# A change to a kernel

A Trainium2 kernel in raw Bass. Each change is traced through the code before it is run; then its result is given, and at the end why.

## The inputs

From the reference program:

~~~python
D_MODEL = 2048
BATCH = 1
SEQ = 256
DEPTH = 1
CHUNK = 64
Q_BLOCK = 128
SB_HEADS = 8
SB_HEAD_DIM = 128
SB_WIDTH = SB_HEADS * SB_HEAD_DIM
SGU_GROUPS = 8
SGU_GROUP_DIM = 128
SGU_WIDTH = SGU_GROUPS * SGU_GROUP_DIM
SGU_LEN = 128
D_FF = 4 * D_MODEL
IN_COLS = 3 * SB_WIDTH + 2 * SGU_WIDTH + 2 * D_MODEL
EPS = 1e-6
GRID_W = 64
CTX_LEN = 256
D_MIX = D_MODEL
HEAD_DIM = 128
NA_WIDTH = D_MIX // 2
NA_HEADS = NA_WIDTH // HEAD_DIM
NA_KH = 8
NA_KW = 16
FN_WIDTH = D_MIX // 4
FN_GROUPS = 4
FN_GROUP_DIM = FN_WIDTH // FN_GROUPS
HY_WIDTH = D_MIX - NA_WIDTH - FN_WIDTH
HY_ORDER = 2
HY_BANDS = 16
HY_EMB = 1 + 2 * HY_BANDS
HY_FILTER_HIDDEN = 64
HY_FAST_DECAY = 0.3
HY_SLOW_DECAY = 1.5
HY_TARGET = 1e-2
HY_MIN_DECAY = math.log(HY_TARGET) / HY_SLOW_DECAY
HY_MAX_DECAY = math.log(HY_TARGET) / HY_FAST_DECAY
CONV_W = 3
D_FF_2 = 11 * D_MODEL // 4
D_IN = 3 * NA_WIDTH + FN_WIDTH + (HY_ORDER + 1) * HY_WIDTH
N_MOD = 6
_drawn_inputs = setup_inputs
def setup_inputs(seed=0):
    out = dict(first_inputs(seed))
    for name, value in second_inputs(seed + 1).items():
        if name != "x":
            out[name + "_2"] = value
    return out
def setup_inputs(seed=0):
    import zlib
    import numpy as np
    out = dict(_drawn_inputs(seed))
    spreads = {}
    factors = {'g_q': 7.911,
     'g_k': 7.71,
     'sgu_ln_g': 3.755,
     'sgu_ln_b': 8.0,
     'b_spatial': 3.613,
     'ada_b_2': 3.287,
     'norm1_g_2': 8.0,
     'norm2_g_2': 8.0,
     'na_rpb_2': 64.0,
     'hy_conv_b_2': 33.996,
     'hy_b1_2': 8.0,
     'hy_b2_2': 8.0,
     'hy_freq_2': 8.0,
     'hy_bias_2': 8.0,
     'mix_norm_g_2': 29.558,
     'ffn_conv_b_2': 23.864,
     'final_norm_g_2': 7.538}
    for name, (base, spread) in spreads.items():
        noise = np.random.default_rng([zlib.crc32(name.encode()), seed]).standard_normal(out[name].shape)
        drawn = base * np.exp(spread * noise) if base else spread * noise
        out[name] = jnp.asarray(drawn.astype(out[name].dtype))
    for name, factor in factors.items():
        out[name] = (out[name] * factor).astype(out[name].dtype)
    return out
~~~

## The kernel

This version passes the check below. Parts that the changes do not touch are left out, as marked.

~~~python
import math
import numpy as np
import concourse.bass as bass
from concourse import mybir
from contextlib import ExitStack
P = 128
T = 256
TT = T // P
D = 2048
KC = D // P
NB = 512
FT = NB // P
SLOTS = 4
HEADS = 8
DH = 128
CHUNK = 64
GRID_W, NA_KH, NA_KW = 64, 8, 16
ROWS = T // GRID_W
FNG = 4
HW = 512
HT = HW // P
D_FF1, D_FF2 = 8192, 5632
STEPS1, STEPS2 = D_FF1 // NB, D_FF2 // NB
N_MOD = 6
EPS = 1e-6
NEG = -1e30
SCALE = DH ** -0.5
L2 = 2 * T
COLS = {}
# ... lines 30 to 35 left out
NCOLS = _n
STEP1, STEP2 = 2 * SLOTS, 3 * SLOTS
C_GATE = 10 * SLOTS
C_OAB = C_GATE + 8 * SLOTS
# ... lines 40 to 44 left out
C_IN2 = C_FF1_TAIL + 3 * SLOTS
C_OUT2 = C_IN2 + 10 * SLOTS
C_FF2 = C_OUT2 + 4 * SLOTS
C_FF2_STEPS = C_FF2 + 2 * SLOTS
FF2_ITERS = (STEPS2 - 3) // 2
C_END = C_FF2 + STEP2 * STEPS2
Q_GATE, Q_OAB, Q_OUT1, Q_FF1 = 10, 18, 22, 26
Q_FF1_TAIL = Q_FF1 + 1 + 5 * (STEPS1 - 2)
Q_IN2 = Q_FF1_TAIL + 9
Q_OUT2 = Q_IN2 + 10
Q_FF2 = Q_OUT2 + 4
Q_END = Q_FF2 + 6 * STEPS2
T_ADA, S_ADA, ADA_AT = 4, 12, [0, 1, 3, 4, 6, 7, 9, 10]
ADA_GATE = 8
ADA_GROUPS = N_MOD * KC // FT
ADA_TAIL = [n * 11 // 16 for n in range(16)]
IN1_COLS = [0, 512, 1024, 1536, 2048, 2560, 4096, 4608, 3072, 3584]
GATE_COL = 5120
IN2_COLS = [1024, 1536, 2048, 2560, 0, 512, 3072, 3584, 4096, 4608]
T_QK, T_ATT, S_ATT, T_LN, T_SGU = 6, 22, 5, 34, 44
T_BIAS, T_ATT2 = 17, 24
E_NORM1, E_OAB, E_OUT1, E_NORM2, E_CTX, E_NORM3, E_OUT2, E_NORM4 = range(8)
WINDOWS = [E_NORM1, E_NORM2, E_NORM3, E_NORM4]
def column_bank(a):
    return 4 if a.i is None and a.base == 6 else 6
class Place:
    def __init__(self, base, i=None, per=0):
        self.base, self.i, self.per = base, i, per
    def plus(self, n):
        return Place(self.base + n, self.i, self.per)
    def value(self, mul=1, plus=0):
        v = self.base * mul + plus
        return v if self.i is None else self.i * (self.per * mul) + v
    def turns(self, n, plus=0, mul=1):
        v = (self.base // n + plus) * mul
        return v if self.i is None else self.i * (self.per // n * mul) + v
    def since(self, n):
        return self.i is not None or self.base >= n
    @property
    def slot(self):
        return self.base % 2
class Chain:
    def __init__(self, eng, sem):
        self.eng, self.sem, self.n = eng, sem, 0
    def did(self, ins):
        ins.then_inc(self.sem, 1)
        self.n += 1
    def settle(self):
        self.eng.wait_ge(self.sem, self.n)
N_IN, N_FF1, N_CTX, N_MIX_IN, N_A, N_F, N_H, N_FF2, N_LAST = range(9)
QUARTERS = [0, 4, 8, 12, 16, 18, 19, 20, 24]
PARTS = [(0, 3), (0, 3), (0,), (0, 2, 3), (0,), (2,), (3,), (0, 3), (0, 2, 3)]
PARTS_BEFORE = [sum(len(p) for p in PARTS[:n]) for n in range(9)]
SUM_BANK = [4, 4, 4, 7, 0, 2, 4, 4, 4]
def ff1_place(j):
    return (Place(C_FF1_STEPS + STEP1 * j.base, j.i, STEP1 * j.per), Place(Q_FF1 + 1 + 5 * j.base, j.i, 5 * j.per),
            Place(ADA_GATE + j.base, j.i, j.per))
def ff2_place(j):
    return (Place(C_FF2_STEPS + STEP2 * j.base, j.i, STEP2 * j.per), Place(Q_FF2 + 2 + 6 * j.base, j.i, 6 * j.per))
def build_program(nc, d, out):
    f32, f32r = mybir.dt.float32, mybir.dt.float32r
    ALU = mybir.AluOpType
    ACT = mybir.ActivationFunctionType
    AX = mybir.AxisListType
    base = 16512
    with ExitStack() as ctx:
        def at(name, shape, offset, dt=f32):
            return nc.alloc_sbuf_tensor_at(name, shape, dt, offset=base + offset)
        def sem(name):
            return ctx.enter_context(nc.semaphore(name))
        K = 1024
        RAW = at("RAW", [P, SLOTS, FT, NB], 0)
        WH = at("WH", [P, 2, FT, NB], 32 * K, f32r)
        WL = at("WL", [P, 2, FT, NB], 48 * K, f32r)
        X = at("X", [P, KC, T], 64 * K)
        XH = at("XH", [P, KC, T], 80 * K, f32r)
        XL = at("XL", [P, KC, T], 96 * K, f32r)
        HH = at("HH", [P, 2, FT, T], 112 * K, f32r)
        HL = at("HL", [P, 2, FT, T], 120 * K, f32r)
        NT = at("NT", [P, KC, T], 112 * K)
        CON = 128 * K
        cols = at("cols", [P, NCOLS], CON)
        small = CON + 2176
        mats = at("mats", [P, 4, P], small)
        mod = at("mod", [P, N_MOD * KC, 2], small + 2048)
        rt = at("rt", [P, 2 * T], small + 2816)
        brow = at("brow", [64, 64], small + 5120)
        ctmp = at("ctmp", [P, 2, KC], small + 5120)
        csig = at("csig", [P, 2, KC], small + 5248)
        gmod = at("gmod", [P, KC], small + 5376)
        lnst = at("lnst", [P, 16], small + 5440)
        cw = at("cw", [P, 4 * FT], small + 5504)
        smx = at("smx", [P, 2, 4], small + 5568)
        epsc = at("epsc", [P, 1], small + 5632)
        AR = small + 5664
        assert 4 * NCOLS <= 2176
        ones, ident, lower, past = (mats[:, n, :] for n in range(4))
        def col(name, n=0, w=1):
            s = COLS[name][0] + n
            return cols[:, s:s + w]
        qT = at("qT", [P, HEADS, T], AR)
        kT = at("kT", [P, HEADS, T], AR + 8 * K)
        v1 = at("v1", [P, TT, 1024], AR + 16 * K)
        uT = at("uT", [P, 8, T], AR + 24 * K)
        vg = at("vg", [P, TT, 1024], AR + 32 * K)
        ga = at("ga", [P, KC, T], AR + 40 * K)
        gb = at("gb", [P, KC, T], AR + 56 * K)
        lng = at("lng", [P, 1024], AR + 40 * K)
        lnb = at("lnb", [P, 1024], AR + 44 * K)
        bsp = at("bsp", [P, 8, P], AR + 48 * K)
        wsp = at("wsp", [P, 8, P], AR + 52 * K)
        t1 = 112 * K
        sgt = at("sgt", [P, 2, 2, T], t1 + 8 * K)
        qk_sq = at("qk_sq", [P, FT, T], t1)
        zs, zneg, lk, lsg, aw = (at(n, [P, 384], t1 + 1536 * k)
                                 for k, n in enumerate(("zs", "zneg", "lk", "lsg", "aw")))
        ada1b = [at("ada1b0", [P, 2, 2, NB], AR + 64 * K),
                 at("ada1b1", [P, 2, 2, NB], AR + 32 * K)]
        ada1c = at("ada1c", [P, 2, NB], t1 + 12 * K)
        MH = at("MH", [P, KC, T], AR, f32r)
        ML = at("ML", [P, KC, T], AR + 16 * K, f32r)
        FR = at("FR", [P, FT, T], AR + 32 * K)
        FQ = at("FQ", [P, FT, T], AR + 36 * K)
        GS = at("GS", [P, FT, T], AR + 40 * K)
        CV = at("CV", [P, FT, T], AR + 44 * K)
        SQ = at("SQ", [P, KC, T], AR)
        adab = at("adab", [P, 2, 2, NB], AR + 16 * K)
        adac = at("adac", [P, 2, 2, NB], AR + 24 * K)
        CX = at("CX", [P, KC, T], AR)
        CSQ = at("CSQ", [P, KC, T], AR + 56 * K)
        q2 = at("q2", [P, HEADS, T], AR)
        k2 = at("k2", [P, HEADS, T], AR + 8 * K)
        v2 = at("v2", [P, TT, 1024], AR + 16 * K)
        kc2 = at("kc2", [P, HEADS, T], AR + 24 * K)
        vc2 = at("vc2", [P, TT, 1024], AR + 32 * K)
        CH = at("CH", [P, KC, T], AR + 40 * K, f32r)
        CL = at("CL", [P, KC, T], AR + 56 * K, f32r)
        bia = at("bia", [P, TT, HEADS * ROWS, GRID_W], AR + 40 * K)
        bsel = at("bsel", [64, 2, 16, P], AR + 56 * K)
        hyC = at("hyC", [P, 12, T], AR + 56 * K)
        fX = at("fX", [P, TT, 512], AR + 68 * K)
        fY = at("fY", [P, FNG, T], AR + 68 * K)
        S2 = at("S2", [P, 2, 2 * T], t1)
        P2 = at("P2", [P, 2, 2 * T], t1 + 4 * K)
        PT = at("PT", [P, 2, 4, T], t1 + 8 * K)
        SM = at("SM", [P, KC, T], AR + 8 * K)
        fcl = at("fcl", [P, TT, 2 * T], 80 * K)
        fcd = at("fcd", [P, 2, P], 84 * K)
        fU = at("fU", [P, FNG, 2 * T], 88 * K)
        KS = at("KS", [P, 2, 5, HW], AR + 24 * K)
        zt = at("zt", [P, TT, HW], AR + 44 * K)
        YS = at("YS", [P, 4, HW], AR + 48 * K)
        hSD = at("hSD", [P, 2, 2, TT, HW], 80 * K)
        dec = at("dec", [P, 2, TT, HW], 96 * K)
        Ef = at("Ef", [P, TT, 6 * P], 104 * K)
        pz = at("pz", [33, T], 110 * K)
        w1h = at("w1h", [33, 64], 111 * K)
        w2h = at("w2h", [64, 64], 111 * K + 512)
        w3h = at("w3h", [64, 2048], t1)
        hdn = at("hdn", [64, 2, T], AR + 52 * K)
        sr = at("sr", [64, 2, T], AR + 54 * K)
        hfb = at("hfb", [P, 2, HW], AR + 48 * K)
        pp = at("pp", [P, 2, 2, HW], t1)
        zT2 = at("zT2", [P, HT, T], t1 + 8 * K)
        Gi = at("Gi", [P, 4, T], t1 + 12 * K)
        PS = ctx.enter_context(nc.psum_tensor("PS", [P, 8, 512], f32))
        def acc_ws(s):
            return PS[:, 2 * s:2 * s + 2, :].rearrange("p b (h t) -> p (b h) t", t=T)
        def acc_as(s):
            return PS[:, 2 * s:2 * s + 2, :]
        def bank(n):
            return PS[:, n, :]
        def ctx_as(n):
            return PS[:, 4 + 2 * (n % 2):6 + 2 * (n % 2), :]
        def ctx_ws(n):
            return ctx_as(n).rearrange("p b (h t) -> p (b h) t", t=T)
        def chunks(w):
            return w.rearrange("(s k p) n -> s p k n", p=P, k=FT)
        w_in, w_out, w_ff1, w_ff2 = map(chunks, (d["w_in"], d["w_out"], d["w_ff1"], d["w_ff2"]))
        w_oa, w_ob, ada_w = map(chunks, (d["w_oa"], d["w_ob"], d["ada_w"]))
        w_in2, w_out2, w_up, w_down = map(chunks, (d["w_in_2"], d["w_out_2"], d["w_up"], d["w_down"]))
        raw_in = [sem(f"raw_in{s}") for s in range(SLOTS)]
        hi_done = sem("hi_done")
        lo_done = sem("lo_done")
        pe_half = sem("pe_half")
        acc_free = [sem("acc_free0"), sem("acc_free1")]
        x_hi = sem("x_hi")
        x_lo = sem("x_lo")
        first_h = sem("first_h")
        first_hi = sem("first_hi")
        first_lo = sem("first_lo")
        x_in = [sem(f"x_in{n}") for n in range(4)]
        bsel_in = [sem("bsel_in0"), sem("bsel_in1")]
        ada1_in = [sem("ada1_in0"), sem("ada1_in1")]
        ada1_acc = sem("ada1_acc")
        ada_in = [sem("ada_in0"), sem("ada_in1")]
        ada_acc = sem("ada_acc")
        ada_sum = sem("ada_sum")
        act_own = sem("act_own")
        dve_own = sem("dve_own")
        names = (
            "cols_in mats_in eps_set ln_in cx_in brow_in four_in e_in mlp_in mlp3_in gi_in outs norm_sq norm_sum "
            "norm_rt norm_h ctx_sq qk_sqd qk_sum qk_rt q_done z_done zs_done zneg_done l_done lk_done cum_done "
            "la_done a_done am_done pv_done o_done ln_var ln_root mix_done sgu_ps s_done b_free merged csig_done "
            "csil_done mt_done mod_done relu_sq hid_hi hid_lo ctx_free bias_ps bias_done sc_done sm_done exp_done "
            "pn_done tp_done pt_done pv2_done a2_done fu_ps fu_done fy_ps fy_done mlp_ps mlp_arg mlp_sin hf_ps "
            "hf_done ks_ps ks_done zt_ps zt_done zf_ps ys_done yi_ps hz_done mix_sq cw_done conv_a conv_b "
            "conv_done gelu_done").split()
        sm = {n: sem(n) for n in names}
        HF = FT // 2
        block = ctx.enter_context(nc.Block())
        @block.sync
        def _(sp):
            def load(c, src):
                if c.since(SLOTS):
                    sp.wait_ge(hi_done, c.value(2, -6))
                    sp.wait_ge(lo_done, c.value(2, -6))
                sp.dma_start(RAW[:, c.base % SLOTS], src).then_inc(raw_in[c.base % SLOTS], 16)
            def cut(view, s, n0):
                return view[s][:, :, n0:n0 + NB] if isinstance(n0, int) else view[s][:, :, bass.ds(n0, NB)]
            def down(c, view, j):
                for s in range(SLOTS):
                    load(c.plus(s), view[j.value()][:, :, s * NB:(s + 1) * NB])
            def wide(c, view, n0):
                for s in range(SLOTS):
                    load(c.plus(s), cut(view, s, n0))
            xq = d["x"].rearrange("(n k p) t -> n p k t", p=P, k=FT)
            for n in range(4):
                sp.dma_start(X[:, 4 * n:4 * n + 4, :], xq[n]).then_inc(x_in[n], 16)
            sp.dma_start(mats[:, :, :], d["mats"]).then_inc(sm["mats_in"], 16)
            sp.dma_start(cols[:, :], d["cols"]).then_inc(sm["cols_in"], 16)
            def load_piece1(c):
                a, n = divmod(c - T_ADA, S_ADA)
                if 0 <= a < ADA_GATE and n in ADA_AT:
                    n = ADA_AT.index(n)
                    order = 8 * a + n
                    if order >= 2:
                        sp.wait_ge(ada1_acc, 4 * order - 4)
                    if a == 5:
                        sp.wait_ge(sm["s_done"], 4)
                    sp.dma_start(ada1b[a // 5][:, order % 2],
                                 cut(ada_w, n // 2, a * NB)[:, 2 * (n % 2):2 * (n % 2) + 2, :])\
                        .then_inc(ada1_in[order % 2], 16)
# ... lines 288 to 303 left out
            def load_piece(a, n, order):
                if order.since(2):
                    sp.wait_ge(ada_acc, order.value(2, -2))
                sp.dma_start(adab[:, order.base % 2], cut(ada_w, n // 2, a.value(NB))[:, 2 * (n % 2):2 * (n % 2) + 2, :])\
                    .then_inc(ada_in[order.base % 2], 16)
            def ff1_step(j, first=False):
                c, _, a = ff1_place(j)
                order = Place(8 * j.base, j.i, 8 * j.per)
                for s in range(STEP1):
                    if s < SLOTS:
                        load(c.plus(s), cut(w_ff1, s, j.value(NB, NB)))
                    else:
                        load(c.plus(s), w_ff2[j.value()][:, :, (s - 4) * NB:(s - 3) * NB])
                    if s >= 2:
                        load_piece(a, s - 2, order.plus(s - 2))
                    elif not first:
                        load_piece(a.plus(-1), s + 6, order.plus(s - 2))
# ... lines 321 to 340 left out
            sp.wait_ge(pe_half, 2 * C_OUT2)
            sp.dma_start(pz[:, :], d["pz"]).then_inc(sm["mlp_in"], 16)
            sp.dma_start(w1h[:, :], d["hy_w1"]).then_inc(sm["mlp_in"], 16)
            sp.dma_start(w2h[:, :], d["hy_w2"]).then_inc(sm["mlp_in"], 16)
            sp.dma_start(fcl[:, :, :], d["fcl"]).then_inc(sm["four_in"], 16)
            sp.dma_start(fcd[:, :, :], d["fcd"]).then_inc(sm["four_in"], 16)
            sp.dma_start(dec[:, :, :, :], d["dec"]).then_inc(sm["e_in"], 16)
            sp.dma_start(Ef[:, :, :], d["ef"]).then_inc(sm["e_in"], 16)
            sp.wait_ge(sm["tp_done"], 2 * HEADS)
            sp.dma_start(w3h[:, :], d["hy_w3"]).then_inc(sm["mlp3_in"], 16)
# ... lines 351 to 354 left out
            def ff2_step(j):
                c, _ = ff2_place(j)
                wide(c, w_up, j.value(NB, NB))
                wide(c.plus(SLOTS), w_up, j.value(NB, D_FF2 + NB))
                down(c.plus(2 * SLOTS), w_down, j)
# ... lines 360 to 367 left out
            for n in range(4):
                sp.wait_ge(sm["norm_h"], QUARTERS[N_LAST] + n + 1)
                sp.dma_start(out.rearrange("(k p) t -> p k t", p=P)[:, 4 * n:4 * n + 4, :],
                             NT[:, 4 * n:4 * n + 4, :]).then_inc(sm["outs"], 16)
            sp.wait_ge(sm["outs"], 64)
        @block.scalar
        def _(act):
            own = Chain(act, act_own)
            A = nc.scalar.activation
            def high_half(c, h):
                if h == 0:
                    act.wait_ge(raw_in[c.base % SLOTS], c.turns(SLOTS, 1, 16))
                if c.since(2):
                    act.wait_ge(pe_half, c.value(2, h - 3))
                hs = slice(HF * h, HF * h + HF)
                A(WH[:, c.base % 2, hs], RAW[:, c.base % SLOTS, hs], ACT.Copy).then_inc(hi_done, 1)
            def high(c):
                high_half(c, 0)
                high_half(c, 1)
            def done(c):
                act.wait_ge(pe_half, c.value(2, 2))
            def evac(c, q, dst, fn, ws=True, scale=1.0):
                done(c)
                A(dst, acc_ws(q.slot) if ws else acc_as(q.slot), fn, scale=scale).then_inc(acc_free[q.slot], 1)
            def root(n, total):
                act.wait_ge(sm["norm_sum"], n + 1)
                if n:
                    act.wait_ge(sm["norm_h"], QUARTERS[n])
                own.did(A(rt[:, 0:T], bank(SUM_BANK[n])[:, 0:T], ACT.Ln, bias=epsc[:, 0:1], scale=1.0 / total))
                own.settle()
                A(rt[:, 0:T], rt[:, 0:T], ACT.Exp, scale=-0.5).then_inc(sm["norm_rt"], 1)
            def split_high(dst, src, n):
                A(dst[:, 4 * n:4 * n + 4, :], src, ACT.Copy).then_inc(x_hi, 1)
            def shifted_high(dst, src, shift, norm, n):
                act.wait_ge(sm["norm_h"], QUARTERS[norm] + n + 1)
                for k in range(4 * n, 4 * n + 4):
                    ins = A(dst[:, k, :], src[:, k, :], ACT.Identity, bias=shift(k))
                ins.then_inc(x_hi, 1)
            def norm_window(norm, e, c, shift=None):
                def first_high():
                    for h in range(2):
                        if h == 0:
                            act.wait_ge(first_h, WINDOWS.index(e) + 1)
                        else:
                            act.wait_ge(sm["norm_h"], QUARTERS[norm] + 1)
                        if shift is None:
                            ins = A(XH[:, 2 * h:2 * h + 2, :], NT[:, 2 * h:2 * h + 2, :], ACT.Copy)
                        else:
                            for k in (2 * h, 2 * h + 1):
                                ins = A(XH[:, k, :], NT[:, k, :], ACT.Identity, bias=shift(k))
                        ins.then_inc(x_hi if h else first_hi, 1)
                def quarter_high(n):
                    if shift is None:
                        act.wait_ge(sm["norm_h"], QUARTERS[norm] + n + 1)
                        split_high(XH, NT[:, 4 * n:4 * n + 4, :], n)
                    else:
                        shifted_high(XH, NT, shift, norm, n)
                high(c)
                high(c.plus(1))
# ... lines 427 to 453 left out
            def gate_out(g):
                dst = (ga if g < 4 else gb)[:, 4 * (g % 4):4 * (g % 4) + 4, :]
                evac(Place(C_GATE + 4 * g + 3), Place(Q_GATE + g), dst, ACT.Sigmoid)
# ... lines 457 to 470 left out
            def branch_high(n):
                done(Place(C_OAB - 4 + n))
                if n == 0:
                    act.wait_ge(sm["o_done"], HEADS)
                    act.wait_ge(sm["s_done"], 4)
                split_high(XH, (qT if n < 2 else uT)[:, 4 * (n % 2):4 * (n % 2) + 4, :], n)
            for c in range(4, C_OAB):
                high(Place(c))
# ... lines 479 to 517 left out
            def relu(c, q, j):
                done(c)
                if j.since(1):
                    act.wait_ge(sm["relu_sq"], j.value())
                A(FR[:, :, :], acc_ws(q.slot), ACT.Relu).then_inc(acc_free[q.slot], 1)
            def hidden_high(j):
                act.wait_ge(sm["relu_sq"], j.value(1, 1))
                if j.since(1):
                    act.wait_ge(sm["hid_lo"], j.value())
                A(HH[:, j.base % 2], FQ[:, :, :], ACT.Copy).then_inc(sm["hid_hi"], 1)
            def context_norm(step, s):
                if step == 0 and 1 <= s < 5:
                    n = s - 1
                    if n == 0:
                        act.wait_ge(sm["cx_in"], 16)
                    A(CSQ[:, 4 * n:4 * n + 4, :], CX[:, 4 * n:4 * n + 4, :], ACT.Square).then_inc(sm["ctx_sq"], 1)
                if step == 1 and s == 0:
                    root(N_CTX, D)
                if step == 1 and s in (2, 3, 5, 6):
                    shifted_high(CH, CX, lambda k: mod[:, k, 1:2], N_CTX, (2, 3, 5, 6).index(s))
# ... lines 538 to 578 left out
            def load_selector(part):
                act.dma_start(bsel[:, part % 2], d["bsel"][:, 16 * part:16 * part + 16, :])\
                    .then_inc(bsel_in[part % 2], 16)
            def bias_out(n):
                act.wait_ge(sm["bias_ps"], n + 1)
                A(bia[:, :, :, 8 * n:8 * n + 8], bank(4 + n % 4).rearrange("p (c t h) -> p t h c", t=TT, c=8),
                  ACT.Copy).then_inc(sm["bias_done"], 1)
# ... lines 586 to 619 left out
            def fourier_tokens(n):
                act.wait_ge(sm["fu_ps"], n + 1)
                A(fU[:, n, :], bank(n % 2), ACT.Copy).then_inc(sm["fu_done"], 1)
            def sine(n):
                act.wait_ge(sm["mlp_arg"], n + 1)
                A(hdn[:, n, :], sr[:, 0, :], ACT.Sin).then_inc(sm["mlp_sin"], 1)
# ... lines 626 to 637 left out
            sine(1)
            for n in range(FNG):
                act.wait_ge(sm["fy_ps"], n + 1)
                A(fY[:, n, :], bank((2, 6)[n % 2])[:, 0:T], ACT.Copy).then_inc(sm["fy_done"], 1)
# ... lines 642 to 644 left out
            def spectrum(n):
                act.wait_ge(sm["ks_ps"], n + 1)
                A(KS[:, n // 5, n % 5, :], bank(n % 2), ACT.Copy).then_inc(sm["ks_done"], 1)
            def to_tokens(o):
                for t in range(TT):
                    act.wait_ge(sm["zt_ps"], TT * o + t + 1)
                    A(zt[:, t, :], bank(2 + t), ACT.Copy).then_inc(sm["zt_done"], 1)
# ... lines 652 to 659 left out
            for n in range(2):
                act.wait_ge(sm["norm_h"], QUARTERS[N_A] + n + 1)
                split_high(XH, SM[:, 4 * n:4 * n + 4, :], n)
            root(N_F, 512)
            act.wait_ge(sm["norm_h"], QUARTERS[N_F] + 1)
            split_high(XH, SM[:, 8:12, :], 2)
            high(Place(C_OUT2 + 2))
            high(Place(C_OUT2 + 3))
            root(N_H, 512)
            act.wait_ge(sm["norm_h"], QUARTERS[N_H] + 1)
            split_high(XH, SM[:, 12:16, :], 3)
            for c in range(C_OUT2 + 4, C_FF2):
                high(Place(c))
            norm_window(N_FF2, E_NORM4, Place(C_FF2), lambda k: mod[:, 3 * KC + k, 0:1])
            def hidden_gate(c, q, j):
                done(c)
                if j.since(1):
                    act.wait_ge(sm["conv_done"], j.value())
                A(GS[:, :, :], acc_ws(q.slot), ACT.Copy).then_inc(acc_free[q.slot], 1)
            def gate_gelu(j):
                act.wait_ge(sm["conv_done"], j.value(1, 1))
                A(CV[:, :, :], CV[:, :, :], ACT.Gelu_apprx_tanh).then_inc(sm["gelu_done"], 1)
            def hidden_high2(q, j):
                act.wait_ge(acc_free[q.slot], q.turns(2, 1))
                A(HH[:, j.base % 2], FQ[:, :, :], ACT.Copy).then_inc(sm["hid_hi"], 1)
            def ff2_step(j, first=False):
                c, q = ff2_place(j)
# ... lines 687 to 711 left out
        def _(dve):
            own = Chain(dve, dve_own)
            V = nc.vector
            stt, tt, ts = V.scalar_tensor_tensor, V.tensor_tensor, V.tensor_scalar
            def low_half(c, h):
                dve.wait_ge(hi_done, c.value(2, h + 1))
                if c.since(2):
                    dve.wait_ge(pe_half, c.value(2, h - 3))
                hs = slice(HF * h, HF * h + HF)
                b = c.base % 2
                tt(WL[:, b, hs], RAW[:, c.base % SLOTS, hs], WH[:, b, hs].bitcast(f32), ALU.subtract)\
                    .then_inc(lo_done, 1)
            def low(c):
                low_half(c, 0)
                low_half(c, 1)
            def done(c):
                dve.wait_ge(pe_half, c.value(2, 2))
            def settled(ins):
                own.did(ins)
                own.settle()
            def quarter(x, n):
                return x[:, 4 * n:4 * n + 4, :]
            def squares(dst, src, n, part):
                ins = tt(quarter(dst, n), quarter(src, n), quarter(src, n), ALU.mult)
                if part:
                    ins.then_inc(sm["norm_sq"], 1)
                else:
                    settled(ins)
            def add_squares(dst, n, part):
                ins = tt(quarter(dst, 0), quarter(dst, 0), quarter(dst, n), ALU.add)
                if part:
                    ins.then_inc(sm["norm_sq"], 1)
                else:
                    settled(ins)
            def inverse_root(n):
                dve.wait_ge(sm["norm_rt"], n + 1)
            def scaled(dst, src, gain, n):
                for k in range(4):
                    ins = stt(dst[:, 4 * n + k, :], src[:, k, :], gain(4 * n + k), rt[:, 0:T],
                              ALU.mult, ALU.mult)
                ins.then_inc(sm["norm_h"], 1)
            def split_low(e, hi, lo, src, n):
                dve.wait_ge(x_hi, 4 * e + n + 1)
                tt(quarter(lo, n), src, quarter(hi, n).bitcast(f32), ALU.subtract).then_inc(x_lo, 1)
            def shifted_low(e, hi, lo, src, shift, n):
                dve.wait_ge(x_hi, 4 * e + n + 1)
                for k in range(4 * n, 4 * n + 4):
                    ins = stt(lo[:, k, :], src[:, k, :], shift(k), hi[:, k, :].bitcast(f32), ALU.add, ALU.subtract)
                ins.then_inc(x_lo, 1)
            def norm_window(norm, e, c, gain, finish, shift=None):
                def quarter_low(n):
                    if shift is None:
                        split_low(e, XH, XL, quarter(NT, n), n)
                    else:
                        shifted_low(e, XH, XL, NT, shift, n)
                def first_low(h):
                    if h == 0:
# ... lines 769 to 772 left out
                    if shift is None:
                        ins = tt(XL[:, t, :], NT[:, t, :], XH[:, t, :].bitcast(f32), ALU.subtract)
                    else:
                        for k in (2 * h, 2 * h + 1):
                            ins = stt(XL[:, k, :], NT[:, k, :], shift(k), XH[:, k, :].bitcast(f32),
                                      ALU.add, ALU.subtract)
                    ins.then_inc(x_lo if h else first_lo, 1)
# ... lines 780 to 784 left out
                for k in range(4):
                    ins = stt(NT[:, k, :], X[:, k, :], gain(k), rt[:, 0:T], ALU.mult, ALU.mult)
                    if k % 2:
                        ins.then_inc(sm["norm_h"] if k == 3 else first_h, 1)
                first_low(0)
                first_low(1)
                scaled(NT, quarter(X, 1), gain, 1)
                scaled(NT, quarter(X, 2), gain, 2)
                quarter_low(1)
                low(c.plus(2))
                scaled(NT, quarter(X, 3), gain, 3)
                quarter_low(2)
                low(c.plus(3))
                quarter_low(3)
            V.memset(epsc[:, :], EPS).then_inc(sm["eps_set"], 1)
            for n in range(4):
                dve.wait_ge(x_in[n], 16)
                squares(NT, X, n, n == 3)
                if n in (1, 2):
                    add_squares(NT, n, n == 2)
            dve.wait_ge(sm["csig_done"], 1)
            tt(ctmp[:, :, :], col("c", 0, 2 * KC).rearrange("p (a k) -> p a k", a=2), csig[:, :, :], ALU.mult)\
# ... lines 807 to 874 left out
            def mod_out(a):
                dve.wait_ge(sm["mt_done"], a.value(1, 1))
                n = a.value(FT)
                dst = mod[:, n:n + FT, :] if a.i is None else mod[:, bass.ds(n, FT), :]
                V.tensor_copy(dst, bank(column_bank(a))[:, 0:2 * FT].rearrange("p (f c) -> p f c", c=2))\
                    .then_inc(sm["mod_done"], 1)
# ... lines 881 to 902 left out
            def branch_low(n):
                split_low(E_OAB, XH, XL, quarter(qT if n < 2 else uT, n % 2), n)
            for c in range(4, C_OAB):
                low(Place(c))
# ... lines 907 to 923 left out
            def merge(g):
                q = Place(Q_OAB + g)
                done(Place(C_OAB + 4 * g + 3))
                if g == 0:
                    for n in range(2):
                        dve.wait_ge(acc_free[n], (Q_GATE + 8) // 2)
                tt(quarter(ga, g), acc_ws(q.slot), quarter(ga, g), ALU.mult).then_inc(acc_free[q.slot], 1)
                tt(quarter(gb, g), ctx_ws(g), quarter(gb, g), ALU.mult).then_inc(sm["b_free"], 1)
                dve.wait_ge(acc_free[q.slot], q.turns(2, 1))
                dve.wait_ge(sm["b_free"], g + 1)
                tt(quarter(ga, g), quarter(ga, g), quarter(gb, g), ALU.add).then_inc(sm["merged"], 1)
# ... lines 935 to 945 left out
            def residual(g):
                q = Place(Q_OUT1 + g)
                done(Place(C_OUT1 + 4 * g + 3))
                tt(quarter(X, g), acc_ws(q.slot), quarter(X, g), ALU.add).then_inc(acc_free[q.slot], 1)
            def residual_squares(c0, q0, g, residual):
                residual(g)
                q = Place(q0 + g)
                dve.wait_ge(acc_free[q.slot], q.turns(2, 1))
                squares(NT, X, g, g == 3)
            for t in range(4 * SLOTS):
                low(Place(C_OUT1 + t))
# ... lines 957 to 962 left out
                if t in (10, 14):
                    add_squares(NT, (t - 6) // 4, t == 14)
                beside_modulation(C_OUT1 + t)
            norm_window(N_FF1, E_NORM2, Place(C_FF1), lambda k: col("g_ff", k),
                        lambda: residual_squares(C_OUT1, Q_OUT1, 3, residual))
            def relu_squared(q, j):
                dve.wait_ge(acc_free[q.slot], q.turns(2, 1))
                if j.since(1):
                    dve.wait_ge(sm["hid_lo"], j.value())
                tt(FQ[:, :, :], FR[:, :, :], FR[:, :, :], ALU.mult).then_inc(sm["relu_sq"], 1)
            def hidden_low(j, before=0):
                dve.wait_ge(sm["hid_hi"], j.value(1, before + 1))
                tt(HL[:, j.base % 2], FQ[:, :, :], HH[:, j.base % 2].bitcast(f32), ALU.subtract)\
                    .then_inc(sm["hid_lo"], 1)
            def down_out(q, c, s):
                done(c)
                tt(quarter(X, s), acc_ws(q.slot), quarter(X, s), ALU.add).then_inc(acc_free[q.slot], 1)
            def gain_of(a, scale_at, name):
                settled(stt(gmod[:, :], mod[:, scale_at:scale_at + KC, a], 1.0, col(name, 0, KC),
                            ALU.add, ALU.mult))
            def add_ada_bias(n0, n1):
                dve.wait_ge(sm["mod_done"], n1 // FT)
                for a in range(2):
                    own.did(tt(mod[:, n0:n1, a], mod[:, n0:n1, a], col("ada_b", n0, n1 - n0), ALU.add))
                own.settle()
# ... lines 988 to 1040 left out
            def complete(q, n, part):
                dve.wait_ge(acc_free[q.slot], q.turns(2, 1))
                squares(SQ, X, n, part)
# ... lines 1044 to 1066 left out
            def ff1_finish():
                for n in (2, 3):
                    down_out(q.plus(5 + n), c.plus(8 + n), n)
                    complete(q.plus(5 + n), n, True)
# ... lines 1071 to 1131 left out
            ROUND = 1.5 * 2 ** 23
# ... lines 1133 to 1154 left out
            dve.wait_ge(sm["e_in"], 32)
            dve.wait_ge(sm["fy_ps"], FNG)
            dve.wait_ge(sm["fu_done"], FNG)
            for n in range(4):
                o, t = n // 2, n % 2
# ... lines 1160 to 1162 left out
                for f in range(2):
                    own.did(tt(hfb[:, f, :], bank(4 + 2 * (n % 2) + f), dec[:, f, t, :], ALU.mult))
                own.settle()
                own.did(tt(hSD[:, o, 0, t, :], hfb[:, 0, :], hfb[:, 1, :], ALU.add))
                tt(hSD[:, o, 1, t, :], hfb[:, 0, :], hfb[:, 1, :], ALU.subtract).then_inc(sm["hf_done"], 1)
            own.settle()
            def products(o):
# ... lines 1170 to 1200 left out
            add_squares(SM, 1, True)
            dve.wait_ge(sm["fy_done"], FNG)
            tt(quarter(SM, 2), fY[:, :, :], fY[:, :, :], ALU.mult).then_inc(sm["norm_sq"], 1)
            gated_output(0)
# ... lines 1205 to 1207 left out
            for n in range(2):
                split_low(E_OUT2, XH, XL, quarter(SM, n), n)
            products(1)
            inverse_root(N_F)
            scaled(SM, fY[:, :, :], lambda k: col("mix", k), 2)
            split_low(E_OUT2, XH, XL, quarter(SM, 2), 2)
            gated_output(1)
            dve.wait_ge(sm["hz_done"], 2)
# ... lines 1216 to 1219 left out
            scaled(SM, quarter(hyC, 2), lambda k: col("mix", k), 3)
            split_low(E_OUT2, XH, XL, quarter(SM, 3), 3)
            def residual2(g):
                q = Place(Q_OUT2 + g)
                done(Place(C_OUT2 + 4 * g + 3))
                for k in range(4):
                    ins = stt(X[:, 4 * g + k, :], acc_ws(q.slot)[:, k, :], mod[:, 2 * KC + 4 * g + k, 0:1],
                              X[:, 4 * g + k, :], ALU.mult, ALU.add)
                ins.then_inc(acc_free[q.slot], 1)
            for t in range(4, 4 * SLOTS):
# ... lines 1230 to 1234 left out
                if t in (10, 14):
                    add_squares(NT, (t - 6) // 4, t == 14)
            norm_window(N_FF2, E_NORM4, Place(C_FF2), lambda k: gmod[:, k:k + 1],
                        lambda: residual_squares(C_OUT2, Q_OUT2, 3, residual2), lambda k: mod[:, 3 * KC + k, 0:1])
# ... lines 1239 to 1259 left out
            def gated(q, c, j):
                done(c)
                dve.wait_ge(sm["gelu_done"], j.value(1, 1))
                dve.wait_ge(sm["hid_lo"], j.value(1, STEPS1))
                tt(FQ[:, :, :], acc_ws(q.slot), CV[:, :, :], ALU.mult).then_inc(acc_free[q.slot], 1)
            def down_out2(q, c, s):
                done(c)
                for k in range(4):
                    ins = stt(X[:, 4 * s + k, :], acc_ws(q.slot)[:, k, :], mod[:, 5 * KC + 4 * s + k, 0:1],
                              X[:, 4 * s + k, :], ALU.mult, ALU.add)
                ins.then_inc(acc_free[q.slot], 1)
# ... lines 1271 to 1311 left out
            for n in range(4):
                scaled(NT, quarter(X, n), lambda k: col("final", k), n)
        @block.tensor
        def _(pe):
            MM = nc.tensor.matmul
            def half_ready(c, h):
                pe.wait_ge(lo_done, c.value(2, h + 1))
            def use(q):
                if q.since(2):
                    pe.wait_ge(acc_free[q.slot], q.turns(2))
            def ws(out, c, xh, xl, first, last, kk):
                b = c.base % 2
                for f in range(FT):
                    cs = slice(f * P, (f + 1) * P)
                    wh, wl = WH[:, b, kk, cs], WL[:, b, kk, cs]
                    MM(out[:, f, :], wh, xh, start=first and f % 2 == 0, stop=False, skip_group_check=True)
                    MM(out[:, f, :], wh, xl, start=False, stop=False, skip_group_check=True)
                    ins = MM(out[:, f, :], wl, xh, start=False, stop=last, skip_group_check=True)
                return ins
            def tok(out, c, xh, xl, first, last, kk):
                b = c.base % 2
                wh, wl = WH[:, b, kk, :], WL[:, b, kk, :]
                for t in range(TT):
                    h, l = xh[:, t * P:(t + 1) * P], xl[:, t * P:(t + 1) * P]
                    MM(out[:, t, :], h, wh, start=first, stop=False)
                    MM(out[:, t, :], h, wl, start=False, stop=False)
                    ins = MM(out[:, t, :], l, wh, start=False, stop=last)
                return ins
            def product(c, q, s, xh, xl, k0=0, first=True, last=True, fn=ws, out=None, e=None):
                if q is not None and first:
# ... lines 1342 to 1349 left out
                for h in range(2):
# ... lines 1351 to 1356 left out
                    ins.then_inc(pe_half, 1)
            def wide(c, q, s, fn=ws, e=None, xh=XH, xl=XL):
                product(c, q, s, xh, xl, 4 * s, s == 0, s == SLOTS - 1, fn, e=e)
            def down(c, q, j, s, before=0):
                if s == 0:
                    pe.wait_ge(sm["hid_lo"], j.value(1, before + 1))
                product(c, q, s, HH[:, j.base % 2], HL[:, j.base % 2])
            def first_columns(c):
                a, n = divmod(c - T_ADA, S_ADA)
# ... lines 1366 to 1379 left out
            def norm_sum(norm, sq, parts=None):
                every = PARTS[norm]
                for n in range(len(every)) if parts is None else parts:
                    if n == 0 and norm:
                        pe.wait_ge(sm["norm_rt"], norm)
                    pe.wait_ge(sm["norm_sq"], PARTS_BEFORE[norm] + n + 1)
                    for k in range(4):
                        ins = MM(bank(SUM_BANK[norm])[:, 0:T], ones, sq[:, 4 * every[n] + k, :],
                                 start=n == 0 and k == 0, stop=n == len(every) - 1 and k == 3)
                    if n == len(every) - 1:
                        ins.then_inc(sm["norm_sum"], 1)
            def spatial_gating(n):
                pe.wait_ge(sm["mix_done"], TT + 1)
                if n >= 2:
                    pe.wait_ge(sm["s_done"], n - 1)
                for g in range(2):
                    for c in range(TT):
                        ins = MM(bank(6 + n % 2)[:, (TT * g + c) * P:(TT * g + c + 1) * P],
                                 vg[:, c, (2 * n + g) * P:(2 * n + g + 1) * P], wsp[:, 2 * n + g, :],
                                 start=True, stop=True)
                ins.then_inc(sm["sgu_ps"], 1)
            def head_sums(n):
                pe.wait_ge(sm["qk_sqd"], n + 1)
                for half in range(2):
                    if n:
                        pe.wait_ge(sm["qk_rt"], 2 * n + half - 1)
                    MM(bank(4 + half), ones, qk_sq[:, 2 * half:2 * half + 2, :], start=True, stop=True)\
                        .then_inc(sm["qk_sum"], 1)
# ... lines 1408 to 1431 left out
            pe.wait_ge(sm["mats_in"], 16)
            norm_sum(N_IN, NT)
            for c in range(C_OAB):
                if T_SGU <= c < T_SGU + 8 and (c - T_SGU) % 2 == 0:
# ... lines 1436 to 1443 left out
            for n in range(4):
                for s in range(SLOTS):
# ... lines 1446 to 1449 left out
                    if s == 2 and n >= 2:
                        pe.wait_ge(sm["b_free"], n - 1)
                    product(c, Place(Q_OAB + n) if s < 2 else None, s, XH, XL, 4 * s, s % 2 == 0, s % 2 == 1,
                            out=acc_ws((Q_OAB + n) % 2) if s < 2 else ctx_ws(n), e=E_OAB)
            for t in range(4 * SLOTS):
                first_columns(C_OUT1 + t)
                if t == 15:
                    norm_sum(N_FF1, NT, [0])
                wide(Place(C_OUT1 + t), Place(Q_OUT1 + t // 4), t % 4, e=E_OUT1, xh=MH, xl=ML)
            norm_sum(N_FF1, NT, [1])
            def sum_columns(a):
                pe.wait_ge(ada_sum, a.value(1, 1 - ADA_GATE))
                pe.wait_ge(sm["mod_done"], a.value())
                for f in range(FT):
                    ins = MM(bank(6)[:, 2 * f:2 * f + 2], adac[:, a.base % 2, 0, f * P:(f + 1) * P],
                             ones[:, 0:2], start=True, stop=True)
                ins.then_inc(sm["mt_done"], 1)
            def ff1_step(j, first=False):
                c, q, a = ff1_place(j)
                for s in range(SLOTS):
                    if s == 3 and not first:
                        sum_columns(a.plus(-1))
                    wide(c.plus(s), q, s)
                for s in range(SLOTS):
                    if first and s == 3:
                        norm_sum(N_CTX, CSQ)
                    down(c.plus(4 + s), q.plus(1 + s), j, s)
# ... lines 1477 to 1506 left out
            def bias_columns(n):
                if n >= 4:
                    pe.wait_ge(sm["bias_done"], n - 3)
                for c in range(8):
                    ins = MM(bank(4 + n % 4)[:, c * 64:(c + 1) * 64], bsel[:, n // 2 % 2, 8 * (n % 2) + c, :],
                             brow[:, :], start=True, stop=True)
                ins.then_inc(sm["bias_ps"], 1)
# ... lines 1514 to 1567 left out
            def fourier_tokens(n):
                if n >= 2:
                    pe.wait_ge(sm["fu_done"], n - 1)
                for t in range(TT):
                    ins = MM(bank(n % 2), fX[:, t, n * P:(n + 1) * P], fcl[:, t, :], start=t == 0, stop=t == 1)
                ins.then_inc(sm["fu_ps"], 1)
            for t in (40, 41, 42):
                attention2_step(t)
            pe.wait_ge(sm["mlp_in"], 48)
            pe.wait_ge(sm["sm_done"], 2 * HEADS)
            MM(bank(4)[0:64, 0:T], w1h[:, :], pz[:, :], start=True, stop=True).then_inc(sm["mlp_ps"], 1)
            pe.wait_ge(sm["four_in"], 32)
            pe.wait_ge(acc_free[0], Q_OUT2 // 2)
# ... lines 1581 to 1586 left out
            pe.wait_ge(sm["mlp_sin"], 1)
            MM(bank(4)[0:64, 0:T], w2h[:, :], hdn[:, 0, :], start=True, stop=True).then_inc(sm["mlp_ps"], 1)
            pe.wait_ge(acc_free[1], Q_OUT2 // 2)
            pe.wait_ge(sm["pt_done"], 2 * HEADS)
            for n in range(FNG):
                pe.wait_ge(sm["fu_done"], n + 1)
                if n >= 2:
                    pe.wait_ge(sm["fy_done"], n - 1)
                for m in range(2):
                    ins = MM(bank((2, 6)[n % 2])[:, 0:T], fcd[:, m, :], fU[:, n, m * T:(m + 1) * T],
                             start=m == 0, stop=m == 1)
                ins.then_inc(sm["fy_ps"], 1)
            def to_tokens(o):
                if o:
                    pe.wait_ge(sm["hz_done"], 1)
                src = hyC if o == 0 else zT2
                for t in range(TT):
                    for k in range(HT):
                        ins = nc.tensor.transpose(bank(2 + t)[:, k * P:(k + 1) * P], src[:, k, t * P:(t + 1) * P],
                                                  ident)
                    ins.then_inc(sm["zt_ps"], 1)
            pe.wait_ge(sm["mlp_sin"], 2)
            pe.wait_ge(sm["mlp3_in"], 16)
            for n in range(4):
                o, t = n // 2, n % 2
                if n == 1:
                    pe.wait_ge(sm["fy_done"], FNG)
                    pe.wait_ge(sm["a2_done"], HEADS)
                if n >= 2:
                    pe.wait_ge(sm["hf_done"], n - 1)
                for f in range(2):
                    c0 = o * 2 * HW + f * HW
                    ins = MM(bank(4 + 2 * (n % 2) + f), hdn[:, 1, t * P:(t + 1) * P], w3h[:, c0:c0 + HW],
                             start=True, stop=True)
                ins.then_inc(sm["hf_ps"], 1)
                if n == 1:
                    to_tokens(0)
            def spectrum(n):
                o, m = n // 5, n % 5
                pe.wait_ge(sm["hf_done"], 2 * o + 2)
                if n >= 2:
                    pe.wait_ge(sm["ks_done"], n - 1)
                e0 = (0, P, 2 * P, 3 * P, 5 * P)[m]
                for t in range(TT):
                    ins = MM(bank(n % 2), Ef[:, t, e0:e0 + P], hSD[:, o, 1 if m in (2, 3) else 0, t, :],
                             start=t == 0, stop=t == 1)
                ins.then_inc(sm["ks_ps"], 1)
            def forward(o):
                pe.wait_ge(sm["zt_done"], TT * (o + 1))
                if o == 0:
                    pe.wait_ge(sm["hf_done"], 4)
                for w, e0 in enumerate((0, P, 4 * P, 3 * P)):
                    for t in range(TT):
                        ins = MM(bank(4 + w), Ef[:, t, e0:e0 + P], zt[:, t, :], start=t == 0, stop=t == 1)
                ins.then_inc(sm["zf_ps"], 1)
            def inverse(o):
                pe.wait_ge(sm["ys_done"], o + 1)
                for k in range(HT):
                    for w in range(4):
                        ins = MM(bank(2 + k // 2)[:, (k % 2) * T:(k % 2 + 1) * T], YS[:, w, k * P:(k + 1) * P],
                                 Gi[:, w, :], start=w == 0, stop=w == 3)
                ins.then_inc(sm["yi_ps"], 1)
            pe.wait_ge(sm["fu_done"], FNG)
            pe.wait_ge(sm["e_in"], 32)
            for n in range(5):
# ... lines 1652 to 1671 left out
            for t in range(4, 4 * SLOTS):
                if t == 15:
                    norm_sum(N_FF2, NT, [0])
                wide(Place(C_OUT2 + t), Place(Q_OUT2 + t // 4), t % 4)
            norm_sum(N_FF2, NT, [1])
            def ff2_step(j):
                c, q = ff2_place(j)
                for s in range(SLOTS):
                    wide(c.plus(s), q, s)
                for s in range(SLOTS):
                    wide(c.plus(4 + s), q.plus(1), s)
                for s in range(SLOTS):
                    down(c.plus(8 + s), q.plus(2 + s), j, s, STEPS1)
# ... lines 1685 to 1696 left out
def shape_constants():
# ... lines 1698 to 1710 left out
    cl = np.concatenate([np.cos(tok), np.sin(tok)], 1) / np.sqrt(T)
    out["fcl"] = cl.reshape(TT, P, 2 * T).transpose(1, 0, 2).astype(f)
    ch = 2 * np.pi * np.outer(r, r) / P
    out["fcd"] = (np.stack([np.cos(ch), -np.sin(ch)], 1) / np.sqrt(P)).astype(f)
    t = np.arange(T)
    ang = 2 * np.pi * np.outer(t, np.arange(T)) / L2
# ... lines 1717 to 1730 left out
    a = (bands * f(2.0 * math.pi / T)).astype(f) * pos
    out["pz"] = np.ascontiguousarray(np.concatenate([tn, np.cos(a), -np.sin(a)], 1).T.astype(f))
    deltas = np.linspace(math.log(1e-2) / 1.5, math.log(1e-2) / 0.3, HW, dtype=f)
    decay = np.exp(-tn * np.abs(deltas)).astype(f)
    back = decay.copy()
    back[0] = 0
    out["dec"] = np.stack([decay, back]).reshape(2, TT, P, HW).transpose(2, 0, 1, 3)
    return out
def lay_out(v):
    def columns(a):
        return np.asarray(a).reshape(-1, P).T
    def padded(a):
        return np.concatenate([a, np.zeros((P - a.shape[0], a.shape[1]), a.dtype)], 0)
    a = {k: v[k][0] for k in ("w_in", "w_oa", "w_ob", "w_out", "w_ff1", "w_ff2", "w_in_2", "w_out_2")}
    a["ada_w"], a["w_up"], a["w_down"] = v["ada_w_2"][0], v["ffn_w_up_2"][0], v["ffn_w_down_2"][0]
# ... lines 1746 to 1766 left out
    a.update(shape_constants())
    return {k: np.ascontiguousarray(x) for k, x in a.items()}
def kernel(**inputs):
    import concourse.bacc as bacc
    from concourse.bass_utils import run_bass_kernel_spmd
    nc = bacc.Bacc("TRN2", target_bir_lowering=False, num_devices=1)
    arrays = lay_out({k: np.asarray(x) for k, x in inputs.items()})
    d = {k: nc.dram_tensor("in_" + k, a.shape, mybir.dt.from_np(a.dtype), kind="ExternalInput").ap()
         for k, a in arrays.items()}
    out = nc.dram_tensor("out", (D, T), mybir.dt.float32, kind="ExternalOutput").ap()
    build_program(nc, d, out)
    r = run_bass_kernel_spmd(nc, [{"in_" + k: a for k, a in arrays.items()}], core_ids=[0])
    return np.ascontiguousarray(r.results[0]["out"].T)[None]
~~~

## The check

Each version is built for the chip and then run in the instruction-level simulator with its race detector on. The run must end, and the outputs must be finite and agree with the reference within bounds. A version can fail by a data race, a semaphore race, a deadlock, NaN or inf, wrong values, a read of memory that it has not written, or a refusal by the build. The simulator fills memory that was never written with NaN and refuses most reads of bytes that still belong to an earlier tile. The race detector takes semaphore waits and drains, with what follows from them, as order. Queue order serves between TensorE's matmuls and transposes, except in the row-tile case below; on another engine it does not order a compute instruction's write after an earlier compute instruction's read, whatever the distance. It also counts as data races, when nothing orders them, two engines on one PSUM bank and 32-partition quadrant, reads included; two matmuls from different row tiles of one tiling mode into one bank and quadrant; and two Pool instructions in which different Q7 cores both read or both write the same 16 partitions, the cores being counted from each operand's start partition. A wait on an engine's compute instruction covers its earlier compute instructions. Most reads of SBUF or PSUM bytes last written under another tensor's name are refused, padding included.

## Change 1, to the kernel above

~~~diff
--- before.py
+++ after.py
@@ -117,12 +117,15 @@
         WH = at("WH", [P, 2, FT, NB], 32 * K, f32r)
         WL = at("WL", [P, 2, FT, NB], 48 * K, f32r)
         X = at("X", [P, KC, T], 64 * K)
-        XH = at("XH", [P, KC, T], 80 * K, f32r)
-        XL = at("XL", [P, KC, T], 96 * K, f32r)
-        HH = at("HH", [P, 2, FT, T], 112 * K, f32r)
-        HL = at("HL", [P, 2, FT, T], 120 * K, f32r)
-        NT = at("NT", [P, KC, T], 112 * K)
-        CON = 128 * K
+        XH = at("XH", [P, KC, T], 80 * K + 32, f32r)
+        XL = at("XL", [P, KC, T], 96 * K + 32, f32r)
+        def hidden_half(name, offset, skip):
+            t = at(name, [P, skip + 2 * FT * T], offset, f32r)
+            return t[:, skip:].rearrange("p (b f t) -> p b f t", b=2, f=FT)
+        HH = hidden_half("HH", 112 * K + 64, 4)
+        HL = hidden_half("HL", 120 * K + 96, 4)
+        NT = at("NT", [P, KC, T], 112 * K + 64)
+        CON = 128 * K + 128
         cols = at("cols", [P, NCOLS], CON)
         small = CON + 2176
         mats = at("mats", [P, 4, P], small)
@@ -153,7 +156,7 @@
         lnb = at("lnb", [P, 1024], AR + 44 * K)
         bsp = at("bsp", [P, 8, P], AR + 48 * K)
         wsp = at("wsp", [P, 8, P], AR + 52 * K)
-        t1 = 112 * K
+        t1 = 112 * K + 64
         sgt = at("sgt", [P, 2, 2, T], t1 + 8 * K)
         qk_sq = at("qk_sq", [P, FT, T], t1)
         zs, zneg, lk, lsg, aw = (at(n, [P, 384], t1 + 1536 * k)
@@ -188,18 +191,18 @@
         P2 = at("P2", [P, 2, 2 * T], t1 + 4 * K)
         PT = at("PT", [P, 2, 4, T], t1 + 8 * K)
         SM = at("SM", [P, KC, T], AR + 8 * K)
-        fcl = at("fcl", [P, TT, 2 * T], 80 * K)
-        fcd = at("fcd", [P, 2, P], 84 * K)
-        fU = at("fU", [P, FNG, 2 * T], 88 * K)
+        fcl = at("fcl", [P, TT, 2 * T], 80 * K + 32)
+        fcd = at("fcd", [P, 2, P], 84 * K + 32)
+        fU = at("fU", [P, FNG, 2 * T], 88 * K + 32)
         KS = at("KS", [P, 2, 5, HW], AR + 24 * K)
         zt = at("zt", [P, TT, HW], AR + 44 * K)
         YS = at("YS", [P, 4, HW], AR + 48 * K)
-        hSD = at("hSD", [P, 2, 2, TT, HW], 80 * K)
-        dec = at("dec", [P, 2, TT, HW], 96 * K)
-        Ef = at("Ef", [P, TT, 6 * P], 104 * K)
-        pz = at("pz", [33, T], 110 * K)
-        w1h = at("w1h", [33, 64], 111 * K)
-        w2h = at("w2h", [64, 64], 111 * K + 512)
+        hSD = at("hSD", [P, 2, 2, TT, HW], 80 * K + 32)
+        dec = at("dec", [P, 2, TT, HW], 96 * K + 32)
+        Ef = at("Ef", [P, TT, 6 * P], 104 * K + 32)
+        pz = at("pz", [33, T], 110 * K + 32)
+        w1h = at("w1h", [33, 64], 111 * K + 32)
+        w2h = at("w2h", [64, 64], 111 * K + 32 + 512)
         w3h = at("w3h", [64, 2048], t1)
         hdn = at("hdn", [64, 2, T], AR + 52 * K)
         sr = at("sr", [64, 2, T], AR + 54 * K)
~~~

### Trace

1. Hunks in order.
 - Hunk 1: XH and XL move by +32 bytes. HH and HL become views, `t[:, skip:].rearrange("p (b f t) -> p b f t", b=2, f=FT)`, of two-dimensional tensors with 4 leading spare elements, at 112K+64 and 120K+96. NT moves by +64. CON moves by +128, and with it cols, mats, mod, rt, brow and the rest, and AR.
 - Hunk 2: t1 moves by +64 (sgt, qk_sq, zs to aw, ada1c, S2, P2, PT, w3h, pp, zT2, Gi).
 - Hunk 3: fcl, fcd, fU, hSD, dec, Ef, pz, w1h and w2h move by +32.
 - No semaphore, wait, PSUM bank or loop is touched.

2. Extents, relative to `base`.
 - X is 16·256·4 = 16 KiB, from 64K to 80K. XH is 80K+32 to 96K+32. XL is 96K+32 to 112K+32.
 - HH's tensor holds 4+2·4·256 = 2052 elements, 8208 bytes: 112K+64 to 120K+80, with data from 112K+80.
 - HL's tensor is 120K+96 to 128K+112, with data from 120K+112.
 - NT is 112K+64 to 128K+64. cols starts at 128K+128.
 - Rounding HH and HL up to 32 bytes gives ends at 120K+96 and 128K+128, exactly the next starts. HH and HL do not meet each other, and HL does not meet cols.

3. Space, since the arena is nearly full.
 - CON = 131072+128 = 131200; small = CON+2176 = 133376; AR = small+5664 = 139040.
 - The highest tensors end at AR+72K: gb (56K+16K), ada1b0 (64K+8K), CL, CSQ, bsel (2·16·128·4 = 16K from 56K), fX and fY (68K+4K).
 - The end is 16512+139040+73728 = 229280.
 - The Trainium skill's SBUF page gives 224 KiB active per partition, 229376 bytes. 96 bytes remain, so the 128-byte growth fits.

4. Do the new starts keep alignment? `base` is 129·128. The added offsets 32, 64, 96 and 128 are multiples of 32, and AR's offset was already only a multiple of 32 (5664 = 177·32). The data of HH starts 16 bytes into its tensor, a multiple of the 4-byte element, which is what the SBUF page asks of an operand. This closes.

5. Are the views legal operands?
 - `t[:, skip:]` has 2048 contiguous elements; with b=2 and f=4 the last factor is 256. The strides are 1024, 256 and 1.
 - `HH[:, j.base % 2]` gives [P, 4, 256], as before, and ACT writes it in `A(HH[:, j.base % 2], FQ[:, :, :], ACT.Copy)`.
 - `.bitcast(f32)` on a slice keeps the element size. Slicing and then splitting a dimension is also done on `bank(column_bank(a))[:, 0:2 * FT].rearrange(...)`.
 - `down` passes the same four-chunk slices to `product`. Partitions start at 0, so no quadrant changes.
 - The unseen part of `product` receives an operand of the same shape.

6. The other aliases of 80K to 112K.
 - fcl is 80K+32 to 84K+32; fcd is 1 KiB from 84K+32; fU is 8 KiB from 88K+32.
 - hSD is 16 KiB and ends at 96K+32; dec ends at 104K+32; Ef, 6 KiB, ends at 110K+32; pz ends at 111K+32; w1h takes 256 bytes; w2h starts at 111K+544 and ends at 111K+800.
 - All of these shift with XH and XL, so each still overlaps the same bytes of them. None reaches NT or t1 at 112K+64. No absolute offset in this region was left behind.

7. t1's tensors shift by the same 64 as NT, so those pairs overlap as before. S2, P2 and PT end at t1+16K, as do zT2 and Gi, and ada1c ends there too: 128K+64, below cols. This closes as geometry.

8. What does change is HH and HL against NT and t1.
 - HH data sits at NT-relative 16 to 8K+16, so buffer 1's last 16 bytes now fall in NT chunk 8 (quarter 2), where HH covered only quarters 0 and 1.
 - HL data sits at 8K+48 to 16K+48, with its last 48 bytes past NT. Buffer 0 of HH reaches 16 bytes into quarter 1, and buffer 0 of HL reaches 48 bytes into quarter 3.
 - Does any order rely on the exact quarter?

9. First write of HH in FF1, j=0.
 - `hidden_high` waits for `relu_sq` at 1. DVE's `relu_squared` comes after the whole E_NORM2 window, and its `acc_free` wait follows ACT's `relu`, which waits in `done(c)` for step 0's last wide product.
 - That product uses XL's quarter 3, whose last writer read NT: `split_low(e, XH, XL, quarter(NT, n), n)`. Part of `product` is left out, but DVE's queue placement and the `relu_sq` increment already cover the NT reads: a wait on a compute instruction covers the earlier compute instructions of that engine.
 - ACT's own NT reads are covered by `dve.wait_ge(x_hi, 4 * e + n + 1)` before those lows. All four quarters are finished, so the shifted boundary is harmless.

10. HL's first write, in `hidden_low`, waits for `hid_hi` at 1, which itself followed `relu_sq`. DVE's own NT reads before it precede `relu_sq`, and ACT waited on that before incrementing `hid_hi`. The write after the earlier reads is ordered by a semaphore, not only by the queue.

11. Middle trip, j=7: buffer 1 of HH is 116K+80 to 120K+80, and buffer 0 ends at 116K+80; HL's are 120K+112 to 124K+112 and on to 128K+112. They are disjoint, so alternation is as before. No printed line uses NT inside the FF1 steps; `complete` squares into SQ.

12. After FF1's last trip, j=15, buffer 1: who overwrites its bytes? In the third window, NT is written after `inverse_root`.
 - `ff1_finish` calls `down_out`, whose `done(c)` waits for the last PE reads of HH and HL, then `complete` for quarters 2 and 3.
 - So every read, including the 16 bytes in quarter 2, is finished before DVE writes any NT quarter. The t1 tensors come later still.

13. FF2: the first HH write in `hidden_high2` waits for `acc_free` of `gated`, which follows the E_NORM4 window on DVE, so NT's reads are covered. After the last step, final `scaled(NT, ...)` writes follow down_out2's `done(c)`. The left-out lines between do not change by the diff. The output DMA reads each NT quarter after `norm_h`.

14. Names of bytes read: NT quarters, XH, HH and HL are each written in full under that name before reading. The 4 spare elements of HH and HL are never read, because every view starts at `skip`. Stale HH bytes in NT chunk 8 are overwritten by NT's full-quarter write first. No NaN or foreign read follows.

15. No fault was found. The riskiest new access is HH buffer 1's last 16 bytes, now in NT quarter 2. The whole-window ordering through `relu_sq` on entry and `done(c)` in `down_out` on exit closes it. The next risk is space, closed by 229280 against 229376. The forecast is a pass.

Verdict before the run: it passes the check (chance of passing: 89 in 100).

### Result

The version passed the check. It also gave the right result on a Trainium2 chip.

## Why change 1 passed

A near version failed with a data race:

~~~text
RaceCondition: Single-core race (core 0)
WRITE(XL_54) without proper synchronization with prior op READ(Ef_126) which is PE instruction #13475, but this WRITE is only synchronized with PE instructions through #13474.
Prior Instruction I-18244 :  PE Matmult wait:S[zt_done]>=4 out=[dt.float32@PS_set+2048:[[4096, 128], [1, 512]]] in=[dt.float32@zt_122_set:[[1024, 128], [1, 512]], dt.float32@Ef_126_set:[[1536, 128], [1, 128]]] start_tensor_calc=True stop_tensor_calc=False tile_size=(128, 128) tile_position=(0, 0) 
[cut]
~~~

From that version to this one:

~~~diff
--- before.py
+++ after.py
@@ -192,16 +192,16 @@
         PT = at("PT", [P, 2, 4, T], t1 + 8 * K)
         SM = at("SM", [P, KC, T], AR + 8 * K)
-        fcl = at("fcl", [P, TT, 2 * T], 80 * K)
-        fcd = at("fcd", [P, 2, P], 84 * K)
-        fU = at("fU", [P, FNG, 2 * T], 88 * K)
+        fcl = at("fcl", [P, TT, 2 * T], 80 * K + 32)
+        fcd = at("fcd", [P, 2, P], 84 * K + 32)
+        fU = at("fU", [P, FNG, 2 * T], 88 * K + 32)
         KS = at("KS", [P, 2, 5, HW], AR + 24 * K)
         zt = at("zt", [P, TT, HW], AR + 44 * K)
         YS = at("YS", [P, 4, HW], AR + 48 * K)
-        hSD = at("hSD", [P, 2, 2, TT, HW], 80 * K)
-        dec = at("dec", [P, 2, TT, HW], 96 * K)
-        Ef = at("Ef", [P, TT, 6 * P], 104 * K)
-        pz = at("pz", [33, T], 110 * K)
-        w1h = at("w1h", [33, 64], 111 * K)
-        w2h = at("w2h", [64, 64], 111 * K + 512)
+        hSD = at("hSD", [P, 2, 2, TT, HW], 80 * K + 32)
+        dec = at("dec", [P, 2, TT, HW], 96 * K + 32)
+        Ef = at("Ef", [P, TT, 6 * P], 104 * K + 32)
+        pz = at("pz", [33, T], 110 * K + 32)
+        w1h = at("w1h", [33, 64], 111 * K + 32)
+        w2h = at("w2h", [64, 64], 111 * K + 32 + 512)
         w3h = at("w3h", [64, 2048], t1)
         hdn = at("hdn", [64, 2, T], AR + 52 * K)
~~~

The danger is `split_low(E_OUT2, XH, XL, quarter(SM, n), n)` for n = 0 and 1. It stands before `products(1)`, so no wait shown there covers PE's `forward(1)`, which still reads `Ef`.

XL's quarters are 4 KiB. In this version quarter 1 runs from 100K+32 to 104K+32, and `Ef = at("Ef", [P, TT, 6 * P], 104 * K + 32)` starts where it ends. The early writes and the `Ef` reads share no byte. `Ef` begins in quarter 2, which is written only after `products(1)`; that body is left out.

The near version moved XL but left `Ef` at 104K, so quarter 1's last 32 bytes lay on `Ef[:, 0, 0:8]`. The message fits. `wait:S[zt_done]>=4` is `TT * (o + 1)` for o = 1. The output at PS+2048 is bank 4. The operand `Ef[:, 0, 0:128]` is `forward(1)`'s first matmul. The XL write was ordered only through PE #13474, one instruction before #13475. The writer is likely the n = 1 `split_low`; the message names XL but its print is cut.

Its printed wait is on `x_hi`, which does not cover that matmul. The rule, from the check and the message, is that a write needs a semaphore after another engine's read. The same hunk also moves `hSD`, whose o = 1 half would otherwise have begun inside XH's quarter 1.

The trace in hindsight. The forecast was right. Step 6 decided it: `Ef` and its neighbours "shift with XH and XL, so each still overlaps the same bytes of them". It stopped at geometry and did not run the early quarter writes against `forward(1)`.

Step 15's "The riskiest new access is HH buffer 1's last 16 bytes" names an overlap that is new in this version, and no run shows it false. It passed over the boundary of XL quarter 1 and `Ef`, where the near run raced on 32 bytes. The other numbers recount correctly, among them 229280 against 229376, which leaves 96 bytes.

Steps 9, 12 and 13 rest partly on left-out step and window lines. The pass settles those doubts for the checker, and the correct chip result fits.

To carry over. When a buffer written quarter by quarter is shifted, move every tensor aliasing it by the same amount, or show that waits order the accesses to the bytes they newly share, and check each quarter's new end against the tensor that begins there and is still being read by another engine.
